# A change to a kernel

A Trainium2 kernel in Tile. Each change is traced through the code before it is run; then its result is given, and at the end why.

## The inputs

From the reference program:

~~~python
D_MODEL = 1024
BATCH = 1
SEQ = 512
DEPTH = 1
POOL_WINDOWS = (2, 4, 8, 16)
POOL_GROUPS = 4
POOL_W = D_MODEL // 2
POOL_GC = POOL_W // POOL_GROUPS
HEAD_DIM = 64
B_HEADS = 8
B_W = B_HEADS * HEAD_DIM
IDX_HEADS = 8
IDX_DIM = 32
DSA_TOPK = 256
C_HEADS = 8
C_KV_GROUPS = 2
C_W = C_HEADS * HEAD_DIM
KVW = C_KV_GROUPS * HEAD_DIM
CMP_LEN = 32
CMP_STRIDE = 16
SLC_LEN = 64
SLC_N = 16
WIN = 512
FORCE_BONUS = 1e4
N_BRANCH = 3
QBLK = 128
LN_EPS = 1e-5
NEG = -1e30
ALPHA = (2 * DEPTH) ** 0.25
BETA = (8 * DEPTH) ** -0.25
IN_WIDTHS = (POOL_W, POOL_W,
             B_W, HEAD_DIM, HEAD_DIM, B_W,
             IDX_HEADS * IDX_DIM, IDX_DIM, IDX_HEADS,
             C_W, KVW, KVW, KVW, KVW, KVW, KVW,
             C_HEADS * 3, C_W,
             N_BRANCH * D_MODEL)
N_IN = sum(IN_WIDTHS)
kernel_name = "hybrid_pool_dsa_nsa_deepnorm"
_drawn_inputs = setup_inputs
def setup_inputs(seed: int = 0) -> dict:
    key = jax.random.key(seed)
    ks = jax.random.split(key, 19)
    nrm = lambda k, shape, s: jax.random.normal(k, shape, jnp.float32) * s
    L, D = DEPTH, D_MODEL
    return {
        "x": nrm(ks[0], (BATCH, SEQ, D), 1.0),
        "w_in": nrm(ks[1], (L, D, N_IN), D ** -0.5),
        "b_in": nrm(ks[2], (L, N_IN), 0.02),
        "pool_w": nrm(ks[3], (L, POOL_GROUPS, POOL_GC, POOL_GC), POOL_GC ** -0.5),
        "pool_b": nrm(ks[4], (L, POOL_GROUPS, POOL_GC), 0.02),
        "pool_scale": 1.0 + nrm(ks[5], (L, POOL_W), 0.02),
        "cmp_pos_k": nrm(ks[6], (L, CMP_LEN, HEAD_DIM), 0.1),
        "cmp_pos_v": nrm(ks[7], (L, CMP_LEN, HEAD_DIM), 0.1),
        "cmp_w1_k": nrm(ks[8], (L, CMP_LEN * HEAD_DIM, HEAD_DIM), (CMP_LEN * HEAD_DIM) ** -0.5),
        "cmp_w2_k": nrm(ks[9], (L, HEAD_DIM, HEAD_DIM), HEAD_DIM ** -0.5),
        "cmp_w1_v": nrm(ks[10], (L, CMP_LEN * HEAD_DIM, HEAD_DIM), (CMP_LEN * HEAD_DIM) ** -0.5),
        "cmp_w2_v": nrm(ks[11], (L, HEAD_DIM, HEAD_DIM), HEAD_DIM ** -0.5),
        "w_proj_a": nrm(ks[12], (L, POOL_W, D), POOL_W ** -0.5 * BETA),
        "w_proj_b": nrm(ks[13], (L, B_W, D), B_W ** -0.5 * BETA),
        "w_proj_c": nrm(ks[14], (L, C_W, D), C_W ** -0.5 * BETA),
        "w_o": nrm(ks[15], (L, D, D), D ** -0.5 * BETA),
        "ln_g": 1.0 + nrm(ks[16], (L, D), 0.02),
        "ln_b": nrm(ks[17], (L, D), 0.02),
    }
def setup_inputs(seed=0):
    import zlib
    import numpy as np
    out = dict(_drawn_inputs(seed))
    spreads = {}
    factors = {'b_in': 8.0,
     'pool_b': 8.0,
     'pool_scale': 8.0,
     'cmp_pos_k': 8.0,
     'cmp_pos_v': 8.0,
     'cmp_w1_k': 8.0,
     'cmp_w2_k': 8.0,
     'cmp_w1_v': 4.354,
     'cmp_w2_v': 4.023,
     'w_proj_b': 3.043,
     'w_proj_c': 2.923,
     'ln_g': 2.86,
     'ln_b': 2.874}
    for name, (base, spread) in spreads.items():
        noise = np.random.default_rng([zlib.crc32(name.encode()), seed]).standard_normal(out[name].shape)
        drawn = base * np.exp(spread * noise) if base else spread * noise
        out[name] = __import__('jax').numpy.asarray(drawn.astype(out[name].dtype))
    for name, factor in factors.items():
        out[name] = (out[name] * factor).astype(out[name].dtype)
    return out
~~~

## The kernel

This version passes the check below. Parts that the changes do not touch are left out, as marked.

~~~python
from contextlib import ExitStack
import concourse.bass as bass
import concourse.tile as tile
from concourse import mybir
from concourse._compat import with_exitstack
F32 = mybir.dt.float32
F32R = mybir.dt.float32r
BF = mybir.dt.bfloat16
F16 = mybir.dt.float16
AF = mybir.ActivationFunctionType
OP = mybir.AluOpType
AX = mybir.AxisListType
PSUM = bass.MemoryType.PSUM
S = 512
D = 1024
NT = S // 128
KT = D // 128
NEG = -1e30
MARK = -3e38
PSC = 2.0 ** 14
ALPHA = 2.0 ** 0.25
NV = 352
I_IQ, I_KK, I_CQ, I_KC, I_VC, I_CZ, I_BQ, I_BZ, I_AX, I_AZ, I_G = (
    1, 3, 5, 9, 10, 11, 15, 19, 23, 27, 31)
NTILES = I_G + 24
EARLY = (0, I_KK)
@with_exitstack
def trunk(ctx, tc, a, out, dbg=None):
    nc = tc.nc
    dbg = dbg or (lambda *_: None)
    cp = ctx.enter_context(tc.tile_pool(name="cp", bufs=1))
    bp = ctx.enter_context(tc.tile_pool(name="bp", bufs=1))
    sp = ctx.enter_context(tc.tile_pool(name="sp", bufs=2))
    pd = ctx.enter_context(tc.tile_pool(name="pd", bufs=2, space=PSUM))
    pm = ctx.enter_context(tc.tile_pool(name="pm", bufs=1, space=PSUM))
    pq = ctx.enter_context(tc.tile_pool(name="pq", bufs=3, space=PSUM))
    pv = ctx.enter_context(tc.tile_pool(name="pv", bufs=2, space=PSUM))
    BUFS = {"x": 8, "wst": 2, "wh": 2, "wl": 2, "s": 3, "p": 2, "pt": 2, "q": 4, "k": 5, "z": 2, "y": 8, "b": 6}
    def big(tag, name, dt=F32, shape=(128, 2, 512)):
        return bp.tile(list(shape), dt, tag=tag, name=name, bufs=BUFS[tag])
# ... lines 41 to 44 left out
    def qps(name):
        return pq.tile([128, 512], F32, tag="pq", name=name)
    def mps(name):
        return pm.tile([128, 512], F32, tag="pm", name=name)
    def f(ap):
        return ap.bitcast(F32)
    def split(h, l, src):
        nc.scalar.activation(h, src, AF.Copy)
        nc.vector.tensor_sub(l, src, f(h))
    def mm3(ps, wh, wl, rh, rl, start, stop):
        nc.tensor.matmul(ps, wh, rh, start=start, stop=False)
        nc.tensor.matmul(ps, wh, rl, start=False, stop=False)
        nc.tensor.matmul(ps, wl, rh, start=False, stop=stop)
    def const(name):
        t = cp.tile(list(a[name].shape), F32, name=name)
        nc.sync.dma_start(t, a[name])
        return t
    POOL = [False]
    def load_w(src, n, tag="w"):
        st = big("wst", f"{tag}_st", F32, (128, 1024))
        h = big("wh", f"{tag}_h", F32R, (128, 1024))
        l = big("wl", f"{tag}_l", F32R, (128, 1024))
        with tc.high_priority():
            nc.sync.dma_start(st[:, :n], src)
            nc.scalar.activation(h[:, :n], st[:, :n], AF.Copy)
            eng = nc.gpsimd if POOL[0] else nc.vector
            eng.tensor_sub(l[:, :n], st[:, :n], f(h[:, :n]))
        return h, l
    xh = [big("x", f"xh{i}", F32R) for i in range(4)]
    xl = [big("x", f"xl{i}", F32R) for i in range(4)]
    early = {}
    def load_x(k):
        st = big("b", "xst", F32, (128, 512))
        nc.sync.dma_start(st, a["xT"][:, k, :])
        split(xh[k // 2][:, k % 2, :], xl[k // 2][:, k % 2, :], st)
    def load_early(i, c, n):
        if c == 0:
            early[i] = [big(t, f"w{i}{t}", d, (128, 1024)) for t, d in (("wst", F32), ("wh", F32R), ("wl", F32R))]
        s = slice(c * 1024 // n, (c + 1) * 1024 // n)
        st, h, l = early[i]
        nc.sync.dma_start(st[:, s], a["wt"][i][:, s])
        split(h[:, s], l[:, s], st[:, s])
    with tc.high_priority():
        for k in range(KT):
            load_x(k)
            if k < 4:
                load_early(EARLY[k // 2], k % 2, 2)
    def X(part, k, s0=0, s1=S):
        return (xh, xl)[part][k // 2][:, k % 2, s0:s1]
    bias = const("bias")
    bhalf = cp.tile([128, NTILES], F32, name="bhalf")
    nc.vector.tensor_scalar(bhalf, bias, 0.5, None, op0=OP.mult)
    def dense(i, m=128, s0=0):
        wh, wl = early[i][1:] if i in early else load_w(a["wt"][i], 1024, f"w{i}")
        ps = dps(f"d{i}")
        n = S - s0
# ... lines 101 to 106 stand in the diff
    def lo(dst, src, b, h):
        nc.vector.scalar_tensor_tensor(dst, src, b, f(h), op0=OP.add, op1=OP.subtract)
    LOW, UPP = slice(0, 64), slice(64, 128)
    def keystack(name, ps, b, r):
        o = LOW if r == UPP else UPP
        kk = big("k", name, F32R)
        hi(kk[r, 0], ps[r], b[r])
        hi(kk[o, 0], ps[r], b[r])
        lo(kk[r, 1], ps[r], b[r], kk[r, 0])
# ... lines 116 to 125 stand in the diff
            lo(q[o, hh], ps[r], b[r], q[r, hh])
        return q
    VH = cp.tile([128, NT, 320], F16, name="vh")
    VL = cp.tile([128, NT, 320], F16, name="vl")
    IW = cp.tile([128, NT, 8], F32, name="iw")
    GS = cp.tile([128, NT, 24], F32, name="gs")
    vscale = cp.tile([128, 1], F32, name="vscale")
    yscale = cp.tile([128, 1], F32, name="yscale")
    ident = cp.tile([128, 128], F32, name="ident")
    def values():
        nc.sync.dma_start(ident, a["ident"])
        bve = big("b", "bve", F32, (128, NV))
        nc.sync.dma_start(bve, bass.AP(tensor=a["bve"].tensor, offset=a["bve"].offset, ap=[[0, 128], [1, NV]]))
        wv = []
# ... lines 140 to 160 stand in the diff
        e2 = sm("ve2", 1, 1)
        nc.vector.tensor_reduce(e2, vm, AX.X, OP.max)
        nc.vector.tensor_scalar(e2, e2, 2.0 ** -100, None, op0=OP.max)
        eb = sp.tile([128, 1], mybir.dt.uint32, name="eb", bufs=1)
        nc.vector.tensor_scalar(eb, e2.bitcast(mybir.dt.uint32), 0x7F800000, None, op0=OP.bitwise_and)
        nc.vector.reciprocal(vscale, eb.bitcast(F32))
        nc.vector.tensor_scalar(vscale, vscale, 2.0 ** 13, None, op0=OP.mult)
        nc.vector.tensor_scalar(yscale, eb.bitcast(F32), 2.0 ** -14 / PSC, None, op0=OP.mult)
        for i in range(2):
            t, v = slice(2 * i, 2 * i + 2), vv[i]
            nc.scalar.activation(VH[:, t], v[:, :, :320], AF.Copy, scale=vscale)
            nc.vector.scalar_tensor_tensor(VL[:, t], v[:, :, :320], vscale, VH[:, t], op0=OP.mult, op1=OP.subtract)
            nc.vector.tensor_scalar(IW[:, t], v[:, :, 320:328], 8 ** -0.5 * 32 ** -0.5, None, op0=OP.mult)
            nc.scalar.activation(GS[:, t], v[:, :, 328:352], AF.Tanh, scale=0.5)
        nc.vector.tensor_scalar(GS, GS, 1.0, PSC * 0.5, op0=OP.add, op1=OP.mult)
# ... lines 176 to 189 stand in the diff
            q = q2[:, hh % 2, :384]
            r = [slice(32 * (hh ^ z), 32 * (hh ^ z) + 32) for z in range(4)]
            l, o = (r[2], r[3]) if hh % 2 == 0 else (r[3], r[2])
            nc.gpsimd.memset(f(q[o]), 0.0)
            hi(q[r[0]], ps[r[0]], b[r[0]])
            if hh % 2:
                hi(q[r[1]], ps[r[0]], b[r[0]])
            else:
                nc.vector.tensor_scalar(q[r[1]], ps[r[0]], b[r[0]], None, op0=OP.add)
            lo(q[l], ps[r[0]], b[r[0]], q[r[0]])
            QI.append(q)
    def index_scores(j):
        n = (j + 1) * 128
        acc = cp.tile([128, n], F32, name=f"acc{j}")
        for h in range(8):
            ps = qps(f"is{j}{h}")[:, :n]
            nc.tensor.matmul(ps, QI[h][:, (j - 1) * 128:j * 128], KI[:, :n], start=True, stop=True)
            rel = big("b", "rel", F32, (128, 512))[:, :n]
            nc.scalar.activation(rel, ps, AF.Relu)
            if h == 0:
# ... lines 210 to 215 stand in the diff
        negm[j] = acc
    def topk_round(j):
        m8 = sm("m8", 8, 6)
        nc.vector.max(m8, negm[j])
        nc.vector.match_replace(negm[j], m8, negm[j], MARK)
    def topk_end(j):
        nc.vector.tensor_scalar(negm[j], negm[j], MARK, NEG, op0=OP.not_equal, op1=OP.mult)
        dbg(f"negm{j}", negm[j])
# ... lines 224 to 240 stand in the diff
            for hf in range(2):
                nc.vector.scalar_tensor_tensor(
                    bk[64 * hf:64 * hf + 64, g],
                    ps[r, 16 * hf:16 * hf + 496].rearrange("p (n l) -> p n l", l=16), b[r],
                    pos[r, None, 16 * hf:16 * hf + 16].to_broadcast([64, 31, 16]),
                    op0=OP.add, op1=OP.add)
# ... lines 247 to 255 stand in the diff
        nc.vector.memset(z, 0.0)
        for g in range(2):
            c = slice(31 * g, 31 * g + 31)
            nc.vector.scalar_tensor_tensor(z[:, g, :, :31], th[:, None, c].to_broadcast([64, 4, 31]), 1.0,
                                           ps[:, None, c].to_broadcast([64, 4, 31]), op0=OP.add, op1=OP.mult)
# ... lines 261 to 283 stand in the diff
            if p < 2:
                nc.vector.tensor_sub(v32, v32, v1)
# ... lines 286 to 303 stand in the diff
                h = u * nh + i
                ps = qps("qk" + nm)[:, :n]
# ... lines 306 to 312 stand in the diff
                nc.scalar.activation(s[:, i], s[:, i], AF.Exp, scale=0.125, bias=nb[:, i:i + 1],
                                     accum_out=den[:, i:i + 1])
            r = sm("r", 4)
            nc.vector.reciprocal(r[:, :nh], den[:, :nh])
            if gate is None:
                nc.vector.tensor_scalar(r[:, :nh], r[:, :nh], PSC, None, op0=OP.mult)
            else:
                nc.vector.tensor_mul(r[:, :nh], r[:, :nh], gate[:, u * nh:(u + 1) * nh])
# ... lines 321 to 344 stand in the diff
                nc.tensor.matmul(ps[:, j, h, :], q, KCL[:, g, :], start=False, stop=True)
        s = big("b", "cs", F32, (128, 4, 4, 32))
        for j in range(NT):
            nc.vector.tensor_add(s[:, j], ps[:, j], mcmp[:, j, None, :].to_broadcast([128, 4, 32]))
        sv = s.rearrange("p j h n -> p (j h) n")
        mx, den, r = sm("cmx", 16, 1), sm("cden", 16, 1), sm("cr", 16, 1)
        nc.vector.tensor_reduce(mx, sv, AX.X, OP.max)
        nc.vector.tensor_sub(sv, sv, mx[:, :, None].to_broadcast([128, 16, 32]))
        nc.scalar.activation(sv, sv, AF.Exp, scale=0.125)
        nc.vector.tensor_reduce(den, sv, AX.X, OP.add)
        nc.vector.reciprocal(r, den)
        rv = r.rearrange("p (j h) -> p j h", h=4)
        nc.vector.tensor_mul(rv, rv, GS[:, :, 12 * g:12 * g + 12:3])
        nc.vector.tensor_scalar(rv[:, 0], rv[:, 0], rowv, None, op0=OP.mult)
        nc.vector.tensor_mul(sv, sv, r[:, :, None].to_broadcast([128, 16, 32]))
        p = big("b", "cpp", F16, (128, 2, 512))
        s2 = s.rearrange("p j h n -> p (j h n)")
        nc.scalar.activation(p[:, 0], s2, AF.Copy)
        nc.vector.tensor_sub(p[:, 1], s2, p[:, 0])
        pt = sp.tile([128, 8, 128], F16, name="cpt", bufs=1)
        nc.sync.dma_start_transpose(pt, p.rearrange("p z n -> p (z n)"))
        return pt
    def cmp_av(acc, j, g, pt):
        for e in range(2):
            for z, vp in ((0, 0), (0, 1), (0, 2), (1, 0), (1, 1)):
                nc.tensor.matmul(acc[:, e, :], VC[vp][:, g, 2 * e:2 * e + 2, :].rearrange("p a d -> p (a d)"),
                                 pt[:, 4 * z + j, :], start=False, stop=False, skip_group_check=True)
    def finish(acc, j, Z, y):
        c = slice(j * 128, j * 128 + 128)
        nc.vector.scalar_tensor_tensor(y[:, :, c], acc, yscale, Z[:, :, c], op0=OP.mult, op1=OP.mult)
    def psum_acc(name):
        return pv.tile([128, 2, 128], F32, tag="pv", name=name)
    YA = []
    PL = {}
    def pool_setup():
        plw = big("b", "plw", F32, (128, 4, 128))
        nc.sync.dma_start(plw, a["pool_w"])
        pl = big("k", "plhl", F32R, (128, 2, 4, 128))
        split(pl[:, 0], pl[:, 1], plw)
        PL["w"] = pl
        for n in ("pool_b", "pool_scale", "rcnt"):
# ... lines 386 to 392 stand in the diff
        for i in range(g + 1):
            nxt = big("b", "xs", F32, (128, 512))
            sft = 1 << i
            nc.gpsimd.tensor_add(nxt[:, sft:], cur[:, sft:], cur[:, :S - sft])
            nc.gpsimd.tensor_copy(nxt[:, :sft], cur[:, :sft])
            cur = nxt
        e = sm("pe", 16, 1)
        nc.vector.tensor_mul(e[:, :w - 1], cur[:, :w - 1], PL["rcnt"][:, :w - 1])
        nc.vector.tensor_sub(e[:, :w - 1], e[:, :w - 1], x0[:, :w - 1])
        nc.vector.scalar_tensor_tensor(x0, cur, 1.0 / w, x0, op0=OP.mult, op1=OP.subtract)
        nc.vector.tensor_copy(x0[:, :w - 1], e[:, :w - 1])
# ... lines 404 to 410 stand in the diff
        ph, pl = big("b", "ph", F32R, (128, 512)), big("b", "pl", F32R, (128, 512))
# ... lines 412 to 417 stand in the diff
            YA.append((big(t, f"yah{g}", F32R), big(t, f"yal{g}", F32R)))
        split(YA[g // 2][0][:, g % 2], YA[g // 2][1][:, g % 2], z)
        dbg(f"ya{g}", z)
# ... lines 421 to 427 stand in the diff
    def branch_d(d, br, Y, t, dst):
        wh, wl = load_w(a["wp"][br, d], 512, f"wp{br}")
        ps = dps("pp")
        for e in range(4):
# ... lines 432 to 530 stand in the diff
        YS[br] = []
        for g in range(2):
            h, l = big(t, f"yh{br}{g}", F32R), big(t, f"yl{br}{g}", F32R)
            split(h, l, src[g])
            YS[br].append((h, l))
# ... lines 536 to 545 stand in the diff
    lng, lnb = big("y", "lng", F32, (128, 1024)), big("y", "lnb", F32, (128, 1024))
    for t_, nme in ((lng, "ln_g"), (lnb, "ln_b")):
        nc.sync.dma_start(t_, bass.AP(tensor=a[nme].tensor, offset=a[nme].offset, ap=[[0, 128], [1, D]]))
    Zt = [big(t, f"z{i}", F32, (128, 1024)) for i, t in enumerate("szzy")]
    for t in range(NT):
        nc.sync.dma_start(Zt[t], a["x"][t * 128:(t + 1) * 128, :])
        nc.gpsimd.tensor_scalar(Zt[t], Zt[t], ALPHA, 1.0, op0=OP.mult, op1=OP.mult)
# ... lines 553 to 560 stand in the diff
            WO.append((h, l))
        for t in range(NT):
            ps = dps("wo")
            c = slice(t * 128, (t + 1) * 128)
            for k in range(KT):
                wh, wl = WO[k // 2]
                mm3(ps, MH[k // 4][:, k % 4, c], ML[k // 2][:, k % 2, c], wh[:, k % 2], wl[:, k % 2],
                    k == 0, k == KT - 1)
            z = Zt[t][:, hf * 512:(hf + 1) * 512]
            nc.vector.scalar_tensor_tensor(z, ps, 0.5, z, op0=OP.mult, op1=OP.add)
            if hf == 0:
                continue
            z = Zt[t]
            st = sm("bst", 12)
            for q in range(2):
                nc.vector.bn_stats(st[:, 6 * q:6 * q + 6], z[:, 512 * q:512 * q + 512])
            mv, ve, y, e = sm("mv", 2), sm("ve", 1), sm("rs", 1), sm("nw", 1)
            nc.vector.bn_aggr(mv, st)
            nc.vector.tensor_scalar(ve, mv[:, 1:2], 1e-5, None, op0=OP.add)
            nc.scalar.activation(y, ve, AF.Sqrt)
            nc.vector.reciprocal(y, y)
            nc.vector.tensor_mul(e, y, y)
            nc.vector.tensor_mul(e, e, ve)
            nc.vector.tensor_scalar(e, e, -0.5, 1.5, op0=OP.mult, op1=OP.add)
            nc.vector.tensor_mul(y, y, e)
            for q in range(2):
                c = slice(512 * q, 512 * q + 512)
                nc.vector.scalar_tensor_tensor(z[:, c], z[:, c], mv[:, 0:1], lng[:, c], op0=OP.subtract, op1=OP.mult)
            for q in range(2):
                c = slice(512 * q, 512 * q + 512)
                nc.vector.scalar_tensor_tensor(z[:, c], z[:, c], y, lnb[:, c], op0=OP.mult, op1=OP.add)
                nc.sync.dma_start(out[t * 128:(t + 1) * 128, c], z[:, c])
def layout(v):
    import numpy as np
    v = {k: np.asarray(x) for k, x in v.items()}
# ... lines 596 to 603 left out
    tiles = [np.concatenate([col["b_k"], col["i_k"], col["i_k"]])]
    tiles += np.split(col["i_q"], 2)
    for g in range(2):
        tiles.append(np.concatenate([col[n][64 * g:64 * g + 64] for n in ("c_ks", "c_kw")]))
    for n in ("c_q", "c_kc", "c_vc", "c_z", "b_q", "b_z", "a_x", "a_z"):
        tiles += np.split(col[n], len(col[n]) // 128)
    for d in range(8):
        tiles += [col["g"][1024 * br + 128 * d:1024 * br + 128 * d + 128] for br in range(3)]
    ix = np.stack(tiles)
    vi = np.concatenate([col[n] for n in ("b_v", "c_vs", "c_vw", "i_w", "c_g")])
    c = np.ascontiguousarray
    r = {
        "x": x,
        "xT": c(x.T.reshape(8, 128, S).transpose(1, 0, 2)),
        "wt": c(w.reshape(8, 128, -1)[:, :, ix].transpose(2, 1, 0, 3).reshape(NTILES, 128, 1024)),
        "bias": c(b[ix].T),
        "wve": c(w[:, vi].reshape(8, 128, NV).transpose(1, 0, 2)),
        "bve": c(b[vi]),
# ... lines 622 to 637 left out
    r["cmask"] = np.concatenate([np.zeros((128, 384), f4), np.where(t[None] <= t[:, None], 0, NEG).astype(f4)], 1)
# ... lines 639 to 645 left out
    return {k: c(x) for k, x in r.items()}
def kernel(**inputs):
    import concourse.bacc as _bacc
    from concourse.bass_utils import run_bass_kernel_spmd as _run
    nc = _bacc.Bacc("TRN2", target_bir_lowering=False, num_devices=1)
    arrays, args = {}, {}
    for name, v in layout(inputs).items():
        arrays[f"in_{name}_dram"] = v
        args[name] = nc.dram_tensor(f"in_{name}_dram", v.shape, mybir.dt.from_np(v.dtype), kind="ExternalInput").ap()
    out = nc.dram_tensor("out_0_dram", (S, D), F32, kind="ExternalOutput").ap()
    with tile.TileContext(nc, schedule_with_timeline_sim=True) as tc:
        trunk(tc, args, out)
    r = _run(nc, [arrays], core_ids=[0])
    return r.results[0]["out_0_dram"].reshape(1, S, D)
~~~

## The check

Each version is built for the chip and then run in the instruction-level simulator with its race detector on. The run must end, and the outputs must be finite and agree with the reference within bounds. A version can fail by a data race, a semaphore race, a deadlock, NaN or inf, wrong values, a read of memory that it has not written, or a refusal by the build. The simulator fills memory that was never written with NaN and refuses most reads of bytes that still belong to an earlier tile. Tile gives a tile its slot at its first write; tiles of one tag take their slots in the order in which the code first writes them, while other ready work may be reordered; a deadlock over slots is found when the kernel is built.

## Change 1, to the kernel above

~~~diff
--- before.py
+++ after.py
@@ -101,6 +101,7 @@
         for k in range(KT):
             w = slice(k * 128, k * 128 + m)
             mm3(ps[:m, :n], wh[:, w], wl[:, w], X(0, k, s0), X(1, k, s0), k == 0, k == KT - 1)
+            yield
         return ps[:, :n], bias[:, i:i + 1]
     def hi(dst, src, b):
         nc.scalar.activation(dst, src, AF.Identity, bias=b)
@@ -116,10 +117,10 @@
         nc.scalar.activation(kk[o, 1], f(kk[r, 1]), AF.Copy)
         return kk
     def keypair(g):
-        ps, b = dense(I_KK + g)
+        ps, b = yield from dense(I_KK + g)
         return [keystack(f"kk{g}{i}", ps, b, (LOW, UPP)[i]) for i in range(2)]
     def queries(i, name):
-        ps, b = dense(i)
+        ps, b = yield from dense(i)
         q = big("q", name, F32R)
         for hh, r, o in ((0, LOW, UPP), (1, UPP, LOW)):
             hi(q[r, hh], ps[r], b[r])
@@ -140,21 +141,28 @@
         for c in range(4):
             st = big("wst", f"wvst{c}", F32, (128, 2, NV))
             h = big("y", f"wvh{c}", F32R, (128, 2, NV))
-            l = big("y", f"wvl{c}", F32R, (128, 2, NV))
+            if c % 2 == 0:
+                l2 = big("pt", f"wvl{c}", F32R, (128, 4, NV))
+            l = l2[:, c % 2 * 2:c % 2 * 2 + 2]
             with tc.high_priority():
                 nc.sync.dma_start(st, a["wve"][:, 2 * c:2 * c + 2, :])
                 split(h, l, st)
             wv.append((h, l))
         vv = [big("s", f"v32{i}", F32, (128, 2, NV)) for i in range(2)]
         mx = sm("vmx", NT, 1)
-        for t in range(NT):
-            ps = qps(f"ve{t}")[:, :NV]
+        for ts in ((0, 1, 2), (3,)):
+            ps = {t: qps(f"ve{t}")[:, :NV] for t in ts}
             for k in range(KT):
-                mm3(ps, X(0, k, t * 128, t * 128 + 128), X(1, k, t * 128, t * 128 + 128),
-                    wv[k // 2][0][:, k % 2, :], wv[k // 2][1][:, k % 2, :], k == 0, k == KT - 1)
-            v = vv[t // 2][:, t % 2]
-            nc.vector.tensor_add(v, ps, bve)
-            nc.vector.tensor_reduce(mx[:, t:t + 1], v[:, :320], AX.X, OP.max, apply_absolute_value=True)
+                for t in ts:
+                    mm3(ps[t], X(0, k, t * 128, t * 128 + 128), X(1, k, t * 128, t * 128 + 128),
+                        wv[k // 2][0][:, k % 2, :], wv[k // 2][1][:, k % 2, :], k == 0, k == KT - 1)
+                    yield
+            for t in ts:
+                v = vv[t // 2][:, t % 2]
+                nc.vector.tensor_add(v, ps[t], bve)
+                nc.vector.tensor_reduce(mx[:, t:t + 1], v[:, :320], AX.X, OP.max, apply_absolute_value=True)
+        yield
+        yield
         nc.vector.tensor_reduce(mx[:, :1], mx, AX.X, OP.max)
         vm = mps("vmt")[:, :128]
         nc.tensor.transpose(vm, mx[:, :1].to_broadcast([128, 128]), ident)
@@ -176,14 +184,14 @@
     KI = cp.tile([128, 512], F32R, name="ki")
     QI, KB, negm = [], [], {}
     def dsa_keys():
-        ps, b = dense(0, m=96)
+        ps, b = yield from dense(0, m=96)
         hi(KI[64:96], ps[64:96], b[64:96])
         hi(KI[0:32], ps[64:96], b[64:96])
         lo(KI[32:64], ps[64:96], b[64:96], KI[64:96])
         lo(KI[96:128], ps[64:96], b[64:96], KI[64:96])
         KB.append(keystack("kb", ps, b, LOW))
     def index_queries(i):
-        ps, b = dense(I_IQ + i, s0=128)
+        ps, b = yield from dense(I_IQ + i, s0=128)
         for hh in range(4):
             if hh % 2 == 0:
                 q2 = big("y", f"qi{i}{hh}", F32R)
@@ -210,6 +218,7 @@
                 nc.vector.tensor_scalar(acc, rel, IW[:, j, 0:1], None, op0=OP.mult)
             else:
                 nc.vector.scalar_tensor_tensor(acc, rel, IW[:, j, h:h + 1], acc, op0=OP.mult, op1=OP.add)
+            yield
         dg = acc[:, j * 128:n]
         nc.vector.tensor_add(dg, dg, cmask[:, 384:512])
         dbg(f"score{j}", acc)
@@ -224,17 +233,15 @@
     KCH = cp.tile([128, 2, 32], F32R, name="kch")
     KCL = cp.tile([128, 2, 32], F32R, name="kcl")
     VC = [cp.tile([128, 2, 4, 64], BF, name=f"vc{p}") for p in range(3)]
-    def compress(i, nm, m):
+    CP = {}
+    def compress_in(i, nm):
         pos = const("pos" + nm)
         w1s = big("y", "w1s", F32, (128, 16, 64))
         w1h = big("y", "w1h", F32R, (128, 16, 64))
         w1l = big("y", "w1l", F32R, (128, 16, 64))
         nc.sync.dma_start(w1s, a["w1" + nm])
         split(w1h, w1l, w1s)
-        w2s, w2h, w2l = (big("b", n, d, (64, m)) for n, d in (("w2s", F32), ("w2h", F32R), ("w2l", F32R)))
-        nc.sync.dma_start(w2s, a["w2" + nm])
-        split(w2h, w2l, w2s)
-        ps, b = dense(i)
+        ps, b = yield from dense(i)
         bk = big("y", "bk", F32, (128, 2, 31, 16))
         for g in range(2):
             r = (LOW, UPP)[g]
@@ -247,9 +254,17 @@
         bh = big("y", "bkh", F32R, (128, 62, 16))
         bl = big("y", "bkl", F32R, (128, 62, 16))
         split(bh, bl, bk.rearrange("p g n l -> p (g n) l"))
+        CP[nm] = w1h, w1l, bh, bl
+    def compress_mid(nm, m):
+        w2s, w2h, w2l = (big("b", n, d, (64, m)) for n, d in (("w2s", F32), ("w2h", F32R), ("w2l", F32R)))
+        nc.sync.dma_start(w2s, a["w2" + nm])
+        split(w2h, w2l, w2s)
+        w1h, w1l, bh, bl = CP[nm]
         ps = mps("cp" + nm)[:64, :62]
         for l in range(16):
             mm3(ps, w1h[:, l, :], w1l[:, l, :], bh[:, :, l], bl[:, :, l], l == 0, l == 15)
+            if l % 4 == 3:
+                yield
         th = sp.tile([64, 62], F32, name="th", bufs=1)
         nc.scalar.activation(th, ps, AF.Tanh, scale=0.5)
         z = big("b", "hz", F32, (64, 2, 4, 32))
@@ -261,23 +276,23 @@
         zh = big("b", "hth", F32R, (64, 2, 4, 32))
         zl = big("b", "htl", F32R, (64, 2, 4, 32))
         split(zh, zl, z)
-        return zh, zl, w2h, w2l
+        CP[nm] = zh, zl, w2h, w2l
     def compress_k():
-        HH, HL, w2h, w2l = compress(I_KC, "k", 128)
+        HH, HL, w2h, w2l = CP["k"]
         ps = mps("kc")[:, :64].rearrange("p (g n) -> p g n", g=2)
         mm3(ps, w2h, w2l, HH[:, :, 0, :], HL[:, :, 0, :], True, True)
         nc.scalar.activation(KCH, ps, AF.Copy, scale=0.5)
         nc.vector.scalar_tensor_tensor(KCL, ps, 0.5, f(KCH), op0=OP.mult, op1=OP.subtract)
+        yield
     def compress_v():
-        HH, HL, w2h, w2l = compress(I_VC, "v", 64)
+        HH, HL, w2h, w2l = CP["v"]
         bmask = const("bmask")
         v32 = sp.tile([128, 2, 64], F32, name="vc32", bufs=1)
+        ps = mps("vc")[:, :128].rearrange("p (g d) -> p g d", g=2)
         for g in range(2):
-            ps = mps("vc")[:, :64]
-            mm3(ps, HH[:, g].rearrange("p r n -> p (r n)"), HL[:, g].rearrange("p r n -> p (r n)"),
+            mm3(ps[:, g], HH[:, g].rearrange("p r n -> p (r n)"), HL[:, g].rearrange("p r n -> p (r n)"),
                 w2h, w2l, True, True)
-            nc.vector.tensor_scalar(v32[:, g], ps, vscale, 0.5, op0=OP.mult, op1=OP.mult)
-        dbg("vc32", v32)
+        nc.vector.tensor_scalar(v32, ps, vscale, 0.5, op0=OP.mult, op1=OP.mult)
         for p in range(3):
             v1 = sp.tile([128, 2, 64], BF, name="vc1", bufs=2)
             nc.vector.tensor_copy(v1, v32)
@@ -286,18 +301,23 @@
             for g in range(2):
                 nc.vector.tensor_mul(VC[p][:, g], v1[:, g, None, :].to_broadcast([128, 4, 64]),
                                      bmask[:, :, None].to_broadcast([128, 4, 64]))
+        yield
     def silu2(i, dst):
-        ps, b = dense(i)
+        ps, b = yield from dense(i)
         nc.scalar.activation(dst, ps, AF.Tanh, scale=0.5, bias=bhalf[:, i:i + 1])
         nc.gpsimd.tensor_scalar(dst, dst, 1.0, 1.0, op0=OP.add, op1=OP.mult)
         nc.vector.scalar_tensor_tensor(dst, ps, b, dst, op0=OP.add, op1=OP.mult)
-    def unit(nm, acc, j, Q, K, mask, vcol, gate, start, between):
-        n = (j + 1) * 128
-        nk = j + 1
-        nsub = 1 if j < 2 else 2
-        nh = 4 // nsub
-        pt = big("pt", "pt" + nm, F16, (128, 2 * nsub * nh * nk, 128))
-        for u in range(nsub):
+    class Unit:
+        def __init__(self, nm, acc, j, Q, K, mask, vcol, gate, start):
+            self.nm, self.acc, self.j, self.Q, self.K = nm, acc, j, Q, K
+            self.mask, self.vcol, self.gate, self.start = mask, vcol, gate, start
+            self.nsub = 1 if j < 2 else 2
+            self.pt = None
+        def front(self, u):
+            nm, j, Q, K, gate = self.nm, self.j, self.Q, self.K, self.gate
+            n, nk = (j + 1) * 128, j + 1
+            nsub = self.nsub
+            nh = 4 // nsub
             s = big("s", "s" + nm, F32, (128, nh, n))
             mx, den = sm("mx", 4), sm("den", 4)
             for i in range(nh):
@@ -306,7 +326,8 @@
                 q = Q[h // 2][:, h % 2, j * 128:(j + 1) * 128]
                 nc.tensor.matmul(ps, q, K[:, 0, :n], start=True, stop=False)
                 nc.tensor.matmul(ps, q, K[:, 1, :n], start=False, stop=True)
-                nc.vector.tensor_tensor_reduce(s[:, i], ps, mask, 1.0, -3e38, OP.add, OP.max, mx[:, i:i + 1])
+                nc.vector.tensor_tensor_reduce(s[:, i], ps, self.mask, 1.0, -3e38, OP.add, OP.max, mx[:, i:i + 1])
+                yield
             nb = sm("nb", 4)
             nc.vector.tensor_scalar(nb[:, :nh], mx[:, :nh], -0.125, None, op0=OP.mult)
             for i in range(nh):
@@ -321,24 +342,29 @@
             p = big("p", "p" + nm, F16, (128, 2, nh, n))
             for i in range(nh):
                 nc.scalar.activation(p[:, 0, i], s[:, i], AF.Copy, scale=r[:, i:i + 1])
-                last = nc.vector.scalar_tensor_tensor(p[:, 1, i], s[:, i], r[:, i:i + 1], p[:, 0, i],
-                                                      op0=OP.mult, op1=OP.subtract)
+                self.last = nc.vector.scalar_tensor_tensor(p[:, 1, i], s[:, i], r[:, i:i + 1], p[:, 0, i],
+                                                           op0=OP.mult, op1=OP.subtract)
             m = 2 * nh * nk
-            nc.sync.dma_start_transpose(pt[:, u * m:(u + 1) * m, :], p.rearrange("p z i n -> p (z i n)"))
-            between(last)
-        if nsub == 1:
-            pw = pt.rearrange("p (z s i k) t -> p z i k s t", z=2, s=2, i=2)
-        else:
-            pw = pt.rearrange("p (s z i k) t -> p z i k s t", s=2, z=2, i=2)
-        for k in range(nk):
-            for z, v in ((0, VH), (0, VL), (1, VH)):
-                for hf in range(2):
-                    nc.tensor.matmul(acc[64 * hf:64 * hf + 64], v[:, k, vcol:vcol + 64], pw[:, z, hf, k],
-                                     start=start, stop=False, skip_group_check=True)
-                start = False
+            if u == 0:
+                self.pt = big("pt", "pt" + nm, F16, (128, nsub * m, 128))
+            nc.sync.dma_start_transpose(self.pt[:, u * m:(u + 1) * m, :], p.rearrange("p z i n -> p (z i n)"))
+        def back(self):
+            if self.nsub == 1:
+                pw = self.pt.rearrange("p (z s i k) t -> p z i k s t", z=2, s=2, i=2)
+            else:
+                pw = self.pt.rearrange("p (s z i k) t -> p z i k s t", s=2, z=2, i=2)
+            start = self.start
+            for k in range(self.j + 1):
+                for z, v in ((0, VH), (0, VL), (1, VH)):
+                    for hf in range(2):
+                        nc.tensor.matmul(self.acc[64 * hf:64 * hf + 64], v[:, k, self.vcol:self.vcol + 64],
+                                         pw[:, z, hf, k], start=start, stop=False, skip_group_check=True)
+                    start = False
+                yield
     def cmp_probs(g, Q):
         ps = mps("sc").rearrange("p (j h n) -> p j h n", j=4, h=4)
         for j in range(NT):
+            yield
             for h in range(4):
                 q = Q[h // 2][:, h % 2, j * 128:(j + 1) * 128]
                 nc.tensor.matmul(ps[:, j, h, :], q, KCH[:, g, :], start=True, stop=False)
@@ -386,7 +412,7 @@
             PL[n] = const(n)
     def pool_x(g):
         w = 2 << g
-        ps, b = dense(I_AX + g)
+        ps, b = yield from dense(I_AX + g)
         x0 = big("b", "x0", F32, (128, 512))
         nc.scalar.activation(x0, ps, AF.Identity, bias=b)
         cur = x0
@@ -404,7 +430,7 @@
         PL["x", g] = x0
     def pool_z(g):
         z = PL["z", g] = big("b", "za", F32, (128, 512))
-        silu2(I_AZ + g, z)
+        yield from silu2(I_AZ + g, z)
         nc.gpsimd.tensor_scalar(z, z, PL["pool_scale"][:, g:g + 1], 0.5, op0=OP.mult, op1=OP.mult)
     def pool_y(g):
         z = PL["z", g]
@@ -412,6 +438,7 @@
         split(ph, pl, PL["x", g])
         ps = mps("pool")
         mm3(ps, PL["w"][:, 0, g], PL["w"][:, 1, g], ph, pl, True, True)
+        yield
         nc.vector.scalar_tensor_tensor(z, ps, PL["pool_b"][:, g:g + 1], z, op0=OP.add, op1=OP.mult)
         if g % 2 == 0:
             t = ("k", "q")[g // 2]
@@ -421,7 +448,7 @@
     M32 = []
     def gate_d(d, br):
         i = I_G + 3 * d + br
-        ps, b = dense(i)
+        ps, b = yield from dense(i)
         t = big("b", "tg", F32, (128, 512))
         nc.scalar.activation(t, ps, AF.Tanh, scale=0.5, bias=bhalf[:, i:i + 1])
         return t
@@ -432,99 +459,153 @@
             w = slice(e * 128, e * 128 + 128)
             yh, yl = Y[e // 2]
             mm3(ps, wh[:, w], wl[:, w], yh[:, e % 2], yl[:, e % 2], e == 0, e == 3)
+            yield
         nc.vector.scalar_tensor_tensor(dst, t, 1.0, ps, op0=OP.add, op1=OP.mult)
     tga = {}
     def merge_g(d):
-        tga[d] = gate_d(d, 0)
+        tga[d] = yield from gate_d(d, 0)
     def merge_a(d):
         if d + 1 < KT:
-            merge_g(d + 1)
+            yield from merge_g(d + 1)
         t = tga[d]
         if d % 2 == 0:
             M32.append(big("y", f"m{d}"))
-        branch_d(d, 0, YA, t, M32[d // 2][:, d % 2])
+        yield from branch_d(d, 0, YA, t, M32[d // 2][:, d % 2])
     kk, qc, qb, zc, zb, cpt = {}, {}, {}, {}, {}, {}
     YC, YB = [], []
     def gate(d, g, i, e, name):
         if e == 0:
             d[g] = big("z", name)
-        silu2(i, d[g][:, e])
+        yield from silu2(i, d[g][:, e])
     def f_kk(g):
-        kk[g] = keypair(g)
+        kk[g] = yield from keypair(g)
     def f_qc(g, e):
-        qc.setdefault(g, []).append(queries(I_CQ + 2 * g + e, f"cq{g}{e}"))
+        q = yield from queries(I_CQ + 2 * g + e, f"cq{g}{e}")
+        qc.setdefault(g, []).append(q)
     def f_qb(g, e):
-        qb.setdefault(g, []).append(queries(I_BQ + 2 * g + e, f"bq{g}{e}"))
+        q = yield from queries(I_BQ + 2 * g + e, f"bq{g}{e}")
+        qb.setdefault(g, []).append(q)
     def f_zc(g, e):
-        gate(zc, g, I_CZ + 2 * g + e, e, f"zc{g}")
+        yield from gate(zc, g, I_CZ + 2 * g + e, e, f"zc{g}")
     def f_zb(g, e):
-        gate(zb, g, I_BZ + 2 * g + e, e, f"zb{g}")
+        yield from gate(zb, g, I_BZ + 2 * g + e, e, f"zb{g}")
     def f_cp(g):
-        cpt[g] = cmp_probs(g, qc[g])
-    class Fill:
-        def __init__(self, items, every, late=0.0):
-            self.items, self.every, self.n = list(items), every, -late
-        def __call__(self, last=None):
-            self.n += self.every
-            while self.items and self.n >= 1:
-                self.n -= 1
-                fn, *args = self.items.pop(0)
-                fn(*args)
+        cpt[g] = yield from cmp_probs(g, qc[g])
+    def f_pool():
+        pool_setup()
+        return
+        yield
+    class Stream:
+        def __init__(self, items):
+            self.items, self.cur, self.credit, self.done = list(items), None, 0.0, set()
+        def step(self, n=1.0):
+            self.credit += n
+            while self.credit >= 1:
+                if self.cur is None:
+                    if not self.items:
+                        return False
+                    self.key = self.items.pop(0)
+                    self.cur = self.key[0](*self.key[1:])
+                try:
+                    next(self.cur)
+                    self.credit -= 1
+                except StopIteration:
+                    self.cur = None
+                    self.done.add((self.key[0].__name__, *(z for z in self.key[1:] if isinstance(z, int))))
+            return True
+        def until(self, *keys):
+            while any(k not in self.done for k in keys):
+                assert self.step(1.0), keys
         def rest(self):
-            for fn, *args in self.items:
-                fn(*args)
+            while self.step(1.0):
+                pass
     cmask = const("cmask")
-    dsa_keys()
-    f_kk(0)
-    values()
-    f_qc(0, 0)
-    f_qc(0, 1)
+    ctx.enter_context(tc.manual_schedule(engines={mybir.EngineType.PE}))
+    st = Stream([(dsa_keys,)])
+    st2 = Stream([(f_kk, 0)])
+    for _ in range(KT + 1):
+        st.step()
+        st2.step()
+    Stream([(index_queries, 0), (f_qc, 0, 0), (values,), (index_queries, 1), (f_qc, 0, 1)]).rest()
     mcmp, rowv = const("mcmp"), const("rowv")
-    def nsa(g, fill, js):
-        YC.append(big("y", f"yc{g}"))
-        def end(j, acc):
-            cmp_av(acc, j, g, cpt[g])
-            finish(acc, j, zc[g], YC[g])
-        before = None
-        for j in js:
-            acc = psum_acc(f"yc{g}{j}")
+    POOL[0] = True
+    F = Stream([(compress_in, I_KC, "k"), (compress_in, I_VC, "v"), (f_zc, 0, 0), (compress_mid, "k", 128),
+                (f_zc, 0, 1), (compress_k,), (compress_mid, "v", 64), (f_qc, 1, 0), (compress_v,), (f_cp, 0),
+                (f_qc, 1, 1), (f_kk, 1), (f_zc, 1, 0), (f_zc, 1, 1), (f_pool,),
+                (pool_x, 0), (pool_z, 0), (pool_x, 1), (pool_y, 0), (pool_z, 1), (f_cp, 1),
+                (f_qb, 0, 0), (pool_y, 1), (f_qb, 0, 1), (f_zb, 0, 0), (f_zb, 0, 1),
+                (pool_x, 2), (pool_z, 2), (pool_x, 3), (pool_y, 2), (pool_z, 3), (merge_g, 0), (pool_y, 3)] +
+               [(f_qb, 1, 0), (f_qb, 1, 1), (f_zb, 1, 0), (f_zb, 1, 1)] +
+               [(merge_a, d) for d in range(KT)])
+    ix = Stream([(index_scores, j) for j in (1, 2, 3)])
+    while ix.step():
+        F.step(0.8)
+    rounds = [(topk_round, j) for _ in range(16) for j in (1, 2, 3)] + [(topk_end, j) for j in (1, 2, 3)]
+    tkn = [0.0]
+    def tk(n):
+        tkn[0] += n
+        while rounds and tkn[0] >= 1:
+            tkn[0] -= 1
+            fn, j = rounds.pop(0)
+            fn(j)
+    work = []
+    for g in range(2):
+        for j in (3, 2, 1, 0):
+            for br in range(2):
+                work.append(("c", g, j, br))
+    for g in range(2):
+        for j in range(NT):
+            work.append(("b", g, j, 0))
+    LAG = 2
+    backs = []
+    accs = {}
+    nsub = 0
+    def tick(n):
+        F.step(n)
+    def flush(limit):
+        while backs and backs[0][0] <= limit:
+            _, un, w = backs.pop(0)
+            kind, g, j, br = w
+            for _ in un.back():
+                tick(RATE[kind] * 0.1)
+            if kind == "b":
+                F.until(("f_zb", g, 0), ("f_zb", g, 1))
+                finish(un.acc, j, zb[g], YB[g])
+            elif br == 1:
+                F.until(("f_cp", g), ("compress_v",), ("f_zc", g, 0), ("f_zc", g, 1))
+                cmp_av(un.acc, j, g, cpt[g])
+                finish(un.acc, j, zc[g], YC[g])
+    RATE = {"c": 8.0, "b": 9.0}
+    for w in work:
+        kind, g, j, br = w
+        if kind == "c":
+            if br == 0:
+                accs[w[:3]] = psum_acc(f"yc{g}{j}")
+            F.until(*([("f_kk", g)] if g else []), *([("f_qc", g, e) for e in range(2)] if g else []))
+            if j == 3 and br == 0:
+                YC.append(big("y", f"yc{g}"))
             gv = GS[:, j, :].rearrange("p (h b) -> p h b", b=3)
-            for br in range(2):
-                unit(f"c{g}{j}{br}", acc, j, qc[g], kk[g][br], cmask[:, (3 - j) * 128:], 64 + 128 * br + 64 * g,
-                     gv[:, 4 * g:4 * g + 4, 1 + br], br == 0, fill)
-            if before:
-                end(*before)
-            before = (j, acc)
-        end(*before)
-    POOL[0] = True
-    tk = Fill([(topk_round, j) for _ in range(16) for j in (1, 2, 3)] + [(topk_end, j) for j in (1, 2, 3)], 2.7, 2.7 * 5)
-    def paced(fill, tk):
-        def go(last):
-            fill()
-            with tc.issue_after(last.ins):
-                tk()
-        return go
-    fill = Fill([(compress_k,), (index_queries, 0), (compress_v,), (index_queries, 1), (f_cp, 0), (index_scores, 1),
-                 (index_scores, 2), (f_zc, 0, 0), (index_scores, 3), (f_zc, 0, 1),
-                 (f_qc, 1, 0), (f_qc, 1, 1), (f_kk, 1), (f_zc, 1, 0), (f_zc, 1, 1), (pool_setup,),
-                 (pool_x, 0), (pool_z, 0), (pool_x, 1), (pool_y, 0), (pool_z, 1)], 1.9)
-    nsa(0, paced(fill, tk), (3, 2, 1, 0))
-    fill.rest()
-    fill = Fill([(f_cp, 1), (f_qb, 0, 0), (f_qb, 0, 1), (f_zb, 0, 0), (f_zb, 0, 1),
-                 (pool_x, 2), (pool_y, 1), (pool_z, 2), (pool_x, 3), (pool_y, 2), (pool_z, 3), (merge_g, 0),
-                 (pool_y, 3)], 1.1)
-    nsa(1, paced(fill, tk), (3, 2, 1, 0))
-    fill.rest()
-    tk.rest()
-    fill = Fill([(f_qb, 1, 0), (f_qb, 1, 1), (f_zb, 1, 0), (f_zb, 1, 1)] +
-                [(merge_a, d) for d in range(KT)], 1.0)
-    for g in range(2):
-        YB.append(big("y", f"yb{g}"))
-        for j in range(NT):
-            acc = psum_acc(f"yb{g}{j}")
-            unit(f"b{g}{j}", acc, j, qb[g], KB[0], cmask[:, 384:] if j == 0 else negm[j], 0, None, True, fill)
-            finish(acc, j, zb[g], YB[g])
-    fill.rest()
+            un = Unit(f"c{g}{j}{br}", accs[w[:3]], j, qc[g], kk[g][br], cmask[:, (3 - j) * 128:],
+                      64 + 128 * br + 64 * g, gv[:, 4 * g:4 * g + 4, 1 + br], br == 0)
+        else:
+            F.until(("f_qb", g, 0), ("f_qb", g, 1))
+            if j == 0:
+                YB.append(big("y", f"yb{g}"))
+            if j:
+                tk(100)
+            un = Unit(f"b{g}{j}", psum_acc(f"yb{g}{j}"), j, qb[g], KB[0], cmask[:, 384:] if j == 0 else negm[j],
+                      0, None, True)
+        for u in range(un.nsub):
+            for _ in un.front(u):
+                tick(RATE[kind] * 0.6 / (4 // un.nsub))
+            with tc.issue_after(un.last.ins):
+                tk(2.3)
+            nsub += 1
+            tick(RATE[kind] * 0.15)
+            flush(nsub - LAG)
+        backs.append((nsub, un, w))
+    flush(1000)
+    F.rest()
     POOL[0] = False
     YS = {}
     for br, (src, t) in ((1, (YB, "q")), (2, (YC, "k"))):
@@ -536,10 +617,14 @@
     MH = [big("pt", f"mh{i}", F32R, (128, 4, 512)) for i in range(2)]
     ML = [big(t, f"ml{i}", F32R) for i, t in enumerate("sspp")]
     for d in range(KT):
-        tg = {br: gate_d(d, br) for br in (2, 1)}
+        tg = {}
+        def gates_d():
+            for br in (2, 1):
+                tg[br] = yield from gate_d(d, br)
+        Stream([(gates_d,)]).rest()
         m = M32[d // 2][:, d % 2]
         for br in (2, 1):
-            branch_d(d, br, YS[br], tg[br], tg[br])
+            Stream([(branch_d, d, br, YS[br], tg[br], tg[br])]).rest()
             nc.gpsimd.tensor_add(m, m, tg[br])
         split(MH[d // 4][:, d % 4], ML[d // 2][:, d % 2], m)
         dbg(f"m{d}", m)
@@ -553,8 +638,7 @@
     for hf in range(2):
         WO = []
         for c in range(4):
-            tag = "x" if hf == 0 or c < 0 else "x"
-            h, l = big(tag, f"woh{hf}{c}", F32R), big(tag, f"wol{hf}{c}", F32R)
+            h, l = big("x", f"woh{hf}{c}", F32R), big("x", f"wol{hf}{c}", F32R)
             st = big("wst", "wo_st", F32)
             nc.sync.dma_start(st, a["wo"][hf, c])
             split(h, l, st)
~~~

### Trace

1. The diff, hunk by hunk.
- `dense` yields after each k, so it and its callers (`keypair`, `queries`, `dsa_keys`, `index_queries`, `compress_in`, `silu2`, `pool_x`, `gate_d`) are generators. Each call holds one `dps` bank.
- `values`: the `wvl` tiles move from tag "y" to two "pt" tiles, and three `qps` groups are open at once.
- `compress` splits into `compress_in` and `compress_mid`, with operands handed over through `CP`. `compress_v` puts both g in one "pm" bank.
- `unit` becomes `Unit.front`/`back`, with `pt` taken at the first sub-block.
- `Fill` becomes `Stream` with credits. `tc.manual_schedule(engines={mybir.EngineType.PE})` fixes PE to written order. F interleaves dense work with the attention units.
- The tail uses `Stream(...).rest()`; the `wo` tag expression is simplified.

2. Generators and keys. `f_kk` and `dsa_keys` get KT+1 = 9 steps: eight yields, then the StopIteration, so both finish. `done` holds names such as `("f_zc", 0, 0)`, which match the `until` calls. `until` would assert on a key that was F's last item, but F's last item is `(merge_a, 7)`, which nothing asks for. `f_pool` has `return` before `yield` and is a legal generator. Closes.

3. `values`. A "pt" tile [128,4,352] in fp32 is 5632 bytes. `mh` in the same tag is 4·512·4 = 8192, so the slot does not grow. Pool pq has three bufs, and `ts = (0,1,2)` opens three groups in three banks, so no `start` clears another group's bits. Tile 3 waits for the `tensor_add` of tile 0, which depends on no later PE work. Closes.

4. `compress_v`: could the second `start=True` in the bank damage g = 0? The Trainium skill's PSUM page says the start clears bits, not data, over the bank. Group g = 0 has all three matmuls done before g = 1 starts, so its data stays. `v32` then reads both. Closes.

5. Tag "y" (8 slots) around `compress_in`. QI holds 4. For k, w1h, w1l, bk and bkh make 8; bkl waits for a QI tile, freed by the `index_scores` matmuls. F's PE work meanwhile is the VC dense and three k of zc00, which use the two pd banks. For v, bkl is a ninth tile and waits for `compress_mid("k")`, which follows zc00 on PE with no need of bkl. Closes.

6. PE order is now literal, so the credits decide which matmul precedes which. F's cumulative yields: compress_in 8, 16; zc00 24; mid k 28; zc01 36; compress_k 37; mid v 41; qc10 49; compress_v 50; cp0 54; qc11 62; kk1 70; zc10 78; zc11 86; pool_x0 94; pool_z0 102; pool_x1 110; pool_y0 111; pool_z1 119; cp1 123; qb00 131; pool_y1 132; qb01 140; zb0 156; pool_x2 164; pool_z2 172; pool_x3 180; pool_y2 181; pool_z3 189; merge_g0 197; pool_y3 198; qb10 206; qb11 214; zb10 222; zb11 230. The index loop gives 24·0.8 = 19.2. Each "c" sub-block gives 4.8 + 1.2 = 6, and each `back` yield 0.8.

7. Can `pool_y(0)` wait for `plhl`? Tag "k" has 5 slots: kb, kk00, kk01, kk10, kk11. `plhl` is the sixth and needs kk00, last read by unit (0,j0,br0). Ten sub-blocks precede that unit, with `back` yields of 4+4+3+3 = 14: 19.2 + 60 + 11.2 = 90.4, ending its front at 95.2. Step 111 comes later. Closes.

8. What of `yah0`, `yal0`, also tag "k"? After kk00 and kk01 go, kb, kk10, kk11 and `plhl` hold four, and yah0 takes the fifth. `yal0` needs kk10, last read by the h = 3 QK of unit (1,j0,br0). Until then `split(YA[...][0]..., YA[...][1]..., z)` cannot finish, so za0 stays in tag "b" (6 slots), and za1 too, since its lower half goes into the same `yal0`.
Next come x0 of g = 2 (held until ph/pl), za2 and x0 of g = 3: five slots. The `xs` chain for g = 3 needs two at once (`nxt` read from `cur`), which makes seven. `ph` for `pool_y(2)` is written after that chain.

9. Is `pool_y(2)`'s matmul on PE before that QK? Before unit (1,j0,br0), 22 sub-blocks are done, with `flush(20)`: 34 back yields. The sum is 19.2 + 132 + 27.2 = 178.4. The front ticks 8·0.6/4 = 1.2 after each head: 179.6, 180.8, 182.0. Step 181 falls in the third tick, after h = 2 and before h = 3.
The ring: QK h = 3 sits behind `pool_y(2)` on PE; that needs `ph`; `ph` needs the `xs` chain; the chain needs za0 freed; za0 needs `yal0`; `yal0` needs kk10; kk10 needs QK h = 3. This cycle closes by a narrow margin, so a second place is worth counting.

10. Tag "q", 4 slots, in written order: cq00, cq01, cq10, cq11, bq00, bq01, yah1, yal1 (`("k", "q")[g // 2]` at g = 2), bq10, bq11. Once cq10 and cq11 go, bq00, bq01, yah1 and yal1 fill it. YA lives until the last `merge_a`, so bq10 needs bq00 or bq01. bq00 is last read by unit b(0,3), u = 0.
`queries` writes bq10 from `ps`, so the qb10 bank stays held, and so does qb11's. Lines 41 to 44, with `dps`, are left out. The pools are pd 2 + pm 1 + pq 3 + pv 2 = 8 banks, so pd cannot have a third.

11. Position of zb10, whose first matmul is step 215. At the start of "b", credits are 19.2 + 144 + 38·0.8 = 193.6. Each "b" sub-block gives 5.4 + 1.35 = 6.75, and each back yield 0.9. After b(0,0) and the back of unit 14: 201.15. After b(0,1) and unit 15: 208.7. After b(0,2) u = 0: 215.45, so zb10's first matmul is already written. b(0,3) starts at 224.9.
zb10's dense needs a pd bank held by qb10 or qb11; those need bq00 or bq01 freed; that needs QKs of b(0,3), behind zb10 on PE. This is a full cycle with a margin of about ten credits. The old code left PE's order free, so the QKs could pass the stalled dense.

12. Remaining places. In the tail, `gates_d` runs to its end before `tg` is read. The two `woh`/`wol` tags were "x" in either arm. `self.last` is set before `issue_after`. All close.

13. Ranking: the "k"/"b" ring at `pool_y(2)` is met first, and the "q"/pd ring at zb10 stands independently. Both rest on slot counts and a fixed PE order, so no timing avoids them. No wrong value or unwritten read was found. The forecast is a deadlock over slots, found when the kernel is built. The doubt left is how strictly the manual schedule holds PE to written order.

Verdict before the run: it deadlocks (chance of passing: 14 in 100).

### Result

The version deadlocked.

~~~text
DeadlockException: Deadlock detected!
Tile yal0_2002 (needed by I-2004, InstTensorTensor from kernel.py::53) is waiting for a slot of tag 'k' of pool 'bp' (bufs=5); all of that tag's slots are held by kb_209, kk10_1456, kk11_1461, plhl_1665, yah0_2001.
Tile w17_h_3043 (needed by I-3046, InstActivation from kernel.py::69) is waiting for a slot of tag 'wh' of pool 'bp' (bufs=2); all of that tag's slots are held by w30_h_2844, w31_h_2935.
Tile w21_st_3224 (needed by I-3227, InstDMACopy from kernel.py::68) is waiting for a slot of tag 'wst' of pool 'bp' (bufs=2); all of that tag's slots are held by w17_st_3042, w18_st_3144.
Tile xs_2815 (needed by I-2816, InstTensorTensor from kernel.py::422) is waiting for a slot of tag 'b' of pool 'bp' (bufs=6); all of that tag's slots are held by x0_2600, x0_2810, xs_2812, za_1764, za_2005, za_2616.
If the tiles on a line above must be live at the same time, raise bufs= for their tag or give some of them another tag.
  line 740, in kernel: with tile.TileContext(nc, schedule_with_timeline_sim=True) as tc:
~~~

## Trying a fix

Steps 8 and 9 found this ring: yal0_2002 wants a "k" slot held by kk10_1456, while xs_2815 is the seventh "b" tile beside za_1764, za_2005, za_2616, x0_2600, x0_2810 and xs_2812. Step 11's separate zb10 ring also needs mending in F's order.

~~~diff
--- before.py
+++ after.py
@@ -535,7 +535,7 @@
                 (pool_x, 0), (pool_z, 0), (pool_x, 1), (pool_y, 0), (pool_z, 1), (f_cp, 1),
                 (f_qb, 0, 0), (pool_y, 1), (f_qb, 0, 1), (f_zb, 0, 0), (f_zb, 0, 1),
-                (pool_x, 2), (pool_z, 2), (pool_x, 3), (pool_y, 2), (pool_z, 3), (merge_g, 0), (pool_y, 3)] +
-               [(f_qb, 1, 0), (f_qb, 1, 1), (f_zb, 1, 0), (f_zb, 1, 1)] +
-               [(merge_a, d) for d in range(KT)])
+                (pool_x, 2), (pool_z, 2), (pool_y, 2), (pool_x, 3), (pool_z, 3), (merge_g, 0), (pool_y, 3)] +
+               [(merge_a, 0), (merge_a, 1), (f_qb, 1, 0), (f_qb, 1, 1), (f_zb, 1, 0), (f_zb, 1, 1)] +
+               [(merge_a, d) for d in range(2, KT)])
     ix = Stream([(index_scores, j) for j in (1, 2, 3)])
     while ix.step():
~~~

With pool_y(2) before pool_x(3), x0_2600 leaves first, so the last xs chain peaks at six "b" tiles. The next tile to need za0's slot is ph of pool_y(3), at step 198, after the QK at 182. Two merges move qb10 to 223 and zb10 to 239; bq00's last QK is written at 227.6 and bq01's at 234.35. Slot counts and space stay unchanged. The risk is a ring in the unreached tail. Chance of passing: 74 in 100.

The patched version passed the check.

The run confirms that the version builds and passes; the patched version was not run on a chip. The patch cures the fault for the check: it adds no edge and keeps the streams, the lag and the fixed PE order, giving up only two filler placements. Neither reordering was tested alone. Both still rest on credit totals: `ph` of `pool_y(3)` must stay behind the QK at 182, and zb10 behind the QK at 227.6, so a changed `RATE` or filler length needs a recount. No other place to mend shows.

## Why change 1 failed

On an engine fixed to written order, filler may not wait, even through other tags, for a slot whose release needs an instruction written later on that engine. The rule comes from the code's manual schedule and slot counts together with the build's refusal. Before the change nothing fixed PE's order, so a ready score matmul could pass a stalled filler matmul.

On a chip. The build stops while the instructions are being ordered, so no program exists and nothing reaches a chip.

The trace in hindsight. The cause was reached. Steps 8 and 9 decided it: five "b" slots plus two `xs` make seven, and step 181 falls before h = 3 is written. Recounted, 90.4, 178.4, 193.6, 215.45 and 224.9 stand. One detail is false: step 10 calls the second pair yah1 and yal1, but `f"yah{g}"` at g = 2 names them `yah2` and `yal2`; its slot count is unaffected.

Step 10's use of pd rests on the left-out `dps`, inferred from bank totals. The second ring, "q" and pd at zb10, was never met alone, since the first stops the build and the patch moved both places at once; the patched version passing does not prove that it was there. The result settles the doubt in step 13: PE is held to written order strictly enough to deadlock.

To carry over. When a change fixes one engine's order and interleaves filler work by credits, count for each filler tile which slot it inherits, and check that every instruction of that engine that the slot's release needs, directly or through other slots, is written before the first instruction of that engine that waits, even indirectly, for that tile.
